# A change to a kernel

A Trainium2 kernel in raw Bass. Each change is traced through the code before it is run; then its result is given, and at the end why.

## The inputs

From the reference program:

~~~python
D_MODEL = 1024
BATCH = 1
SEQ = 256
DEPTH = 2
D_MIX = D_MODEL
HEAD_DIM = 64
RET_HEADS = 4
RET_WIDTH = RET_HEADS * HEAD_DIM
RET_CHUNK = 128
ROPE_BASE = 10000.0
NSA_HEADS = 8
NSA_KV_HEADS = 2
NSA_GROUP = NSA_HEADS // NSA_KV_HEADS
NSA_WIDTH = NSA_HEADS * HEAD_DIM
NSA_KV_WIDTH = NSA_KV_HEADS * HEAD_DIM
CMP_LEN = 32
CMP_STRIDE = 16
SEL_LEN = 64
N_SELECT = 16
WINDOW = 512
NSA_QBLOCK = 64
N_BRANCH = 3
FORCE_SCORE = 1.0e4
LRU_WIDTH = D_MIX - RET_WIDTH - NSA_WIDTH
LRU_BLOCKS = 4
LRU_BLOCK_DIM = LRU_WIDTH // LRU_BLOCKS
CONV_WIDTH = 4
LRU_C = 8.0
DEEPNORM_ALPHA = (2.0 * DEPTH) ** 0.25
DEEPNORM_BETA = (8.0 * DEPTH) ** -0.25
LN_EPS = 1e-5
IN_SIZES = (RET_WIDTH,) * 4 + (NSA_WIDTH,) + (NSA_KV_WIDTH,) * 6 + (NSA_WIDTH, NSA_HEADS * N_BRANCH, LRU_WIDTH, LRU_WIDTH)
D_IN = sum(IN_SIZES)
IN_SPLIT_POINTS = tuple(int(v) for v in np.cumsum(IN_SIZES)[:-1])
N_MIXERS = 2
DSW_GROUPS = ((128, 1), (512, 4), (2048, 16))
DSW_N_GROUPS = len(DSW_GROUPS)
def setup_inputs(seed=0):
    out = dict(first_inputs(seed))
    for name, value in second_inputs(seed + 1).items():
        if name != "x":
            out[name + "_2"] = value
    return out
def setup_inputs(seed=0):
    import zlib
    import numpy as np
    out = dict(_drawn_inputs(seed))
    spreads = {}
    factors = {'nsa_cmp_pos': 4.6,
     'lru_conv_b': 4.727,
     'lru_b_a': 8.0,
     'lru_b_x': 8.0,
     'norm_mix_2': 6.167,
     'norm_ffn_2': 3.516,
     'a_q_gain_2': 8.0,
     'a_k_gain_2': 8.0,
     'b_q_gain_2': 8.0,
     'b_k_gain_2': 8.0}
    for name, (base, spread) in spreads.items():
        noise = np.random.default_rng([zlib.crc32(name.encode()), seed]).standard_normal(out[name].shape)
        drawn = base * np.exp(spread * noise) if base else spread * noise
        out[name] = __import__('jax').numpy.asarray(drawn.astype(out[name].dtype))
    for name, factor in factors.items():
        out[name] = (out[name] * factor).astype(out[name].dtype)
    return out
~~~

## The kernel

This version passes the check below. Parts that the changes do not touch are left out, as marked.

~~~python
import math
from contextlib import ExitStack
import numpy as np
import concourse.bass as bass
from concourse import mybir
S = 256
TT = S // 128
D = 1024
KD = D // 128
HD = 64
LAYERS = 2
D_IN = 3352
D_FF = 4096
RET_HEADS, NSA_HEADS, NSA_GROUPS, DSW_GROUPS, DSW_HEADS, MOBA_HEADS = 4, 8, 2, 3, 8, 16
# ... lines 15 to 24 left out
    half = HD // 2
# ... lines 26 to 55 left out
def build(nc, dram, out):
    F = mybir.dt.float32
# ... lines 58 to 63 left out
    FIRST = {}
    def add_blocks(name, w, row0, rows, col_list, form, use):
        FIRST.setdefault(name, len(BLOCKS))
        for c0, n in col_list:
            BLOCKS.append(dict(w=w, row0=row0, kts=rows // 128, c0=c0, n=n, form=form, use=use,
                               first=True, last=True, act0=0, name=name))
# ... lines 70 to 95 left out
    CHUNKS = [(b, j) for b in range(NB) for j in range(BLOCKS[b]["kts"] // 4)]
    CHUNK0 = [sum(x["kts"] // 4 for x in BLOCKS[:b]) for b in range(NB + 1)]
    RAW = 3
    RING = 4
# ... lines 100 to 107 left out
    def bank(b, half):
        return b - max(f for f in PAIRED if f <= b) if paired(b) else half
    def ready(b, half):
        return 2 * (b - bank(b, half)) + 2 * half + bank(b, half) + 1 if paired(b) else 2 * b + half + 1
    def freed(b, half):
        before = sum(d["last"] for d in BLOCKS[:b])
        return before - bank(b, half) + half + 1 if paired(b) else before + 1
# ... lines 115 to 117 left out
    X0, Y0, X1, Y1, DSW_U, DSW_Y, FFN0_U, MOBA_U, MOBA_Y, FFN1_U = range(10)
# ... lines 119 to 121 left out
    UNIT0 = [0, 16, 32, 40]
# ... lines 123 to 137 left out
    with ctx:
        def sb(name, shape, dt=F):
            return ctx.enter_context(nc.sbuf_tensor(name, shape, dt))
        def sem(name):
            return ctx.enter_context(nc.semaphore(name))
# ... lines 143 to 186 left out
        def cut(at, n, pattern=None, **sizes):
# ... lines 188 to 233 left out
        ps = [ctx.enter_context(nc.psum_tensor(f"ps{i}", [128, 512], F)) for i in (0, 1)]
        ps_mid = ctx.enter_context(nc.psum_tensor("ps_mid", [128, 2560], F))
        ps23, ps4, ps5, ps6 = ps_mid[:, 0:1024], ps_mid[:, 1024:1536], ps_mid[:, 1536:2048], ps_mid[:, 2048:2560]
# ... lines 237 to 247 left out
        acc_free = [sem("acc_free0"), sem("acc_free1")]
# ... lines 249 to 272 left out
        stg_ps = sem("stg_ps")
        stg_a = sem("stg_a")
# ... lines 275 to 296 left out
        ttr_done = sem("ttr_done")
# ... lines 298 to 330 left out
        FOLD_BANK = [ps_mid[:, 512 * i:512 * i + 512] for i in range(5)] + [ps7]
# ... lines 332 to 348 left out
        NEEDS = {"in0": X0, "out0": Y0, "in1": X1, "out1": Y1, "dsw": DSW_U, "dswo": DSW_Y,
                 "up0": FFN0_U, "moba": MOBA_U, "mobao": MOBA_Y, "up1": FFN1_U}
        def bank_of(a, i):
            return act_bank[i]
        def qk_block(b):
            if BLOCKS[b]["name"] == "dsw":
                i = b - FIRST["dsw"]
# ... lines 356 to 361 stand in the diff
            return [(ps5[:, S * c:S * c + S], [0], c) for c in range(2)]
        USED_BY = ["in0", "out0", "in1", "out1", "dsw", "dswo", "up0", "moba", "mobao", "up1"]
        last_block = {}
        for b, d in enumerate(BLOCKS):
            last_block[d["name"]] = b
        def blocks(name):
            return range(FIRST[name], last_block[name] + 1)
        def free_count(b):
            return sum(d["last"] for d in BLOCKS[:b])
# ... lines 371 to 379 left out
            c = CHUNK0[b + 1] - 1 if half else CHUNK0[b]
            return [c + RING] if c + RING < len(CHUNKS) and (half or BLOCKS[b]["kts"] == 8) else []
        HIDDEN0 = {0: 0, 1: 16}
# ... lines 383 to 388 stand in the diff
            if i < 2 and a in (FFN0_U, FFN1_U):
                return early_acts[:, 0, 2 * i:2 * i + 2, :], early_acts[:, 1, 2 * i:2 * i + 2, :]
            return act_hi[:, 2 * i:2 * i + 2, :], act_lo[:, 2 * i:2 * i + 2, :]
        def block_operand(p):
# ... lines 393 to 397 left out
        def _(sp):
# ... lines 399 to 407 left out
            for half in range(2):
                sp.wait_ge(acc_free[half], free_count(NB) - 1)
            sp.dma_start(rows[:, :, 0:512], x[:, :, 0:512]).then_inc(out_done, 16)
            for half in range(2):
                sp.wait_ge(acc_free[half], free_count(NB))
# ... lines 413 to 415 left out
        def _(pool):
            def compression_operands(l):
# ... lines 418 to 432 left out
                for half in range(2):
                    pool.wait_ge(acc_free[half], free_count(b) + 1)
# ... lines 435 to 458 left out
            with nc.allow_non_contiguous_dma(reason="vectors of one element per partition"):
# ... lines 460 to 481 left out
                for u in range(DSW_HEADS + MOBA_HEADS):
                    g = UNIT0[2] + u
                    if u < 4:
                        for half in range(2):
                            pool.wait_ge(acc_free[half], freed(FIRST["dsw"] + 4, half))
                        pool.wait_ge(vec_out, 32)
                    elif DSW_HEADS <= u < DSW_HEADS + 4:
                        for half in range(2):
                            pool.wait_ge(acc_free[half], free_count(FIRST["moba"]))
                    else:
                        pool.wait_ge(ttr_done, g - 4 + 1)
# ... lines 493 to 501 left out
        def _(pe):
            def operand(b, half, k):
# ... lines 504 to 506 left out
                elif name in ("in1", "dsw") and b == FIRST[name]:
                    pe.wait_ge(at_lo, ACT0[NEEDS[name]] + 2 * half + k // 4 + 1)
                elif name in ("out0", "out1") and b == FIRST[name] and half == 0:
                    pe.wait_ge(at_lo, ACT0[NEEDS[name]] + Y_ORDER.index(k) // 2 + 1)
                elif b == FIRST[name] and half == 0:
                    a = NEEDS[name]
                    pe.wait_ge(at_lo, min(ACT0[a] + LRU_CHUNK[a] + k // 2 + 1, ACT0[a + 1]))
            def token_steps(b, half, ks):
# ... lines 515 to 530 stand in the diff
                    if hidden:
                        ah = h_hi[:, d["act0"] + k, 128 * half:128 * half + 128]
                        al = h_lo[:, d["act0"] + k, 128 * half:128 * half + 128]
                    elif d["name"] == "mobao" and k < 4:
                        hi, at_h, lo, at_l = block_operand(k)
                        ah = hi[:, at_h, 128 * half:128 * half + 128]
                        al = lo[:, at_l, 128 * half:128 * half + 128]
                    else:
                        ah = act_hi[:, k, 128 * half:128 * half + 128]
                        al = act_lo[:, k, 128 * half:128 * half + 128]
                    wh, wl = w_hi[:, c % RING, k % 4, 0:n], w_lo[:, c % RING, k % 4, 0:n]
                    pe.matmul(o, ah, wh, start=first, stop=False)
                    pe.matmul(o, ah, wl, start=False, stop=False)
                    mm = pe.matmul(o, al, wh, start=False, stop=last)
                    if k == order[-1]:
                        mm.then_inc(acc_ready, 1)
                    elif half == 1 and k % 4 == 3:
                        mm.then_inc(w_used, 1)
                    yield
            def tokens(b, half, ks):
                for _ in token_steps(b, half, ks):
                    pass
            def feature_steps(b, j):
                d = BLOCKS[b]
                c = CHUNK0[b] + j
                pe.wait_ge(w_lo_done, c + 1)
                for f in range(4):
                    if j == 0 and f % 2 == 0:
                        pe.wait_ge(acc_free[f // 2], freed(b, f // 2) - 1)
                    o = ps[f // 2][:, (f % 2) * S:(f % 2) * S + S]
                    cols = slice(128 * f, 128 * f + 128)
                    for k in range(4 * j, 4 * j + 4):
                        if f == 0 and k % 2 == 0:
                            operand(b, 0, k)
                        wh, wl = w_hi[:, c % RING, k % 4, cols], w_lo[:, c % RING, k % 4, cols]
# ... lines 566 to 571 left out
                        if k == 4 * j + 3:
                            if j == 1 and f % 2 == 1:
                                mm.then_inc(acc_ready, 1)
                            elif j == 0 and f == 3:
                                mm.then_inc(w_used, 1)
                        if k % 2:
                            yield
# ... lines 579 to 582 left out
            def chunk_steps(b, j):
                if BLOCKS[b]["form"] == "feat":
                    yield from feature_steps(b, j)
                else:
                    for half in range(2):
                        yield from token_steps(b, half, range(4 * j, 4 * j + 4))
            def part(b, j, halfway=None):
                if BLOCKS[b]["form"] == "feat":
                    features(b, j, halfway)
                    return
                ks = range(4 * j, 4 * j + 4) if BLOCKS[b]["kts"] == 8 else range(2 * j, 2 * j + 2)
                tokens(b, 0, ks)
                if halfway:
                    halfway()
                tokens(b, 1, ks)
            def pair(b, midway, at, k, halves=(0, 1)):
                for half in halves:
                    for i in range(2):
                        tokens(b + i, half, range(k))
                        if (half, i) == at:
                            midway()
                        tokens(b + i, half, range(k, 8))
            def gemms(name, count=None, halfway=None, after={}):
                for i, b in enumerate(blocks(name)[:count]):
                    if paired(b):
                        if i == 0:
                            pair(b, lambda: normalized_acts((name == "dsw") * 1, 1), (0, 1), 4)
                        continue
                    for j in range(2):
                        part(b, j, halfway=halfway if i == j == 0 else None)
                        if (i, j) in after:
                            after[i, j]()
                    if b == BIAS_BLOCK:
                        bias_vectors()
            def bias_vectors():
# ... lines 618 to 620 left out
                for k in range(4):
                    cols = slice(8 * k, 8 * k + 8) if k < 3 else slice(0, 16)
                    o = (ps23[:, 0:512], ps23[:, 512:1024], ps6, ps7)[k]
                    mm = pe.matmul(o[0:8 if k < 3 else 16, 0:384], relb[:, cols], hot[0:33, k, :], start=True, stop=True)
                mm.then_inc(vec_ps, 1)
            def residual_acts(name, part):
                for t in range(TT):
                    pe.wait_ge(acc_free[t], free_count(last_block[name]) + part)
                    for i in (2 * part, 2 * part + 1):
                        for k in (0, 1):
                            mm = pe.transpose(act_bank[i][:, 128 * (2 * k + t):128 * (2 * k + t) + 128],
                                              x[:, t, 128 * (2 * i + k):128 * (2 * i + k) + 128], ident[:, :])
                        if t == TT - 1:
                            mm.then_inc(at_ps, 1)
            def normalized_acts(l, t):
                pe.wait_ge(ln_norm, TT * l + t + 1)
                for k in range(KD):
# ... lines 638 to 650 left out
            def retained_acts(l):
                pe.wait_ge(ret_done, l + 1)
                pe.wait_ge(ttr_done, UNIT0[l] + 16)
# ... lines 654 to 688 left out
            def nsa_pair_scores(l, p):
# ... lines 690 to 693 left out
                else:
                    pe.wait_ge(ttr_done, UNIT0[l] + 2 * p)
# ... lines 696 to 699 left out
                for e in range(2):
                    pe.matmul(ps23[:, 512 * e:512 * e + S], q[e][:, 128:256], k[e][:, :], start=True, stop=True)
                for e in range(2):
                    mm = pe.matmul(ps23[:, 512 * e + S:512 * e + 384], q[e][:, 0:128], k[e][:, 0:128], start=True, stop=True)
# ... lines 704 to 706 left out
            def nsa_weight_transposes(l, u):
                pe.wait_ge(p_scaled, UNIT0[l] + u + 1)
# ... lines 709 to 728 left out
            def stage_pair(ph, p):
                if p == 0:
                    pe.wait_ge(qk_norm, 8)
                if p == 4:
                    pe.wait_ge(qk_norm, 10)
                for c, (bank, _, _) in enumerate(stage_plan(ph, p)):
                    for t in range(2):
                        mm = pe.transpose(bank[:, 128 * t:128 * t + 128], qkv[:, t, 1024 * c + 128 * p:1024 * c + 128 * p + 128], ident[:, :])
                    mm.then_inc(stg_ps, 1)
            def staged(ph, p):
                s = STG0[ph] + len(stage_plan(ph, p)) * (p + 1)
                pe.wait_ge(stg_a, s // 2)
                pe.wait_ge(stg_d, s // 2)
            def fold(i, n):
                bank = FOLD_BANK[n]
# ... lines 744 to 750 left out
                for j, src in enumerate(folded(n % 2 == 0, i, n // 2)[0]):
                    for t in range(2):
                        mm = pe.transpose(bank[:, S * j + 128 * t:S * j + 128 * t + 128], src[:, t, :], ident[:, :])
                mm.then_inc(fold_ps, 1)
            def dil_pair_scores(p):
# ... lines 756 to 758 left out
                else:
                    pe.wait_ge(ttr_done, UNIT0[2] + 2 * p)
# ... lines 761 to 777 left out
            def dil_transposes(u, g):
                if g:
                    part_emptied(u, g - 1)
                else:
                    pe.wait_ge(p_scaled, UNIT0[2] + u + 1)
# ... lines 783 to 801 left out
            def dilated():
# ... lines 803 to 808 left out
                def ahead(count):
                    for _ in range(count):
                        next(rest)
# ... lines 812 to 821 left out
                for p in range(4):
                    for e in range(2):
                        if p == 0:
                            pe.wait_ge(acc_free[e], free_count(FIRST["dswo"]))
# ... lines 826 to 838 left out
            def block_scores(p):
                staged(3, p)
                if p:
                    pe.wait_ge(ttr_done, UNIT0[3] + 2 * p)
                q = [stage[64 * e:64 * e + 64, p % 2, 0, :] for e in range(2)]
                k = [stage[64 * e:64 * e + 64, p % 2, 1, :] for e in range(2)]
                for e in range(2):
                    pe.matmul(ps23[:, 512 * e:512 * e + S], q[e][:, 128:256], k[e][:, :], start=True, stop=True)
                for e in range(2):
                    mm = pe.matmul(ps23[:, 512 * e + S:512 * e + 384], q[e][:, 0:128], k[e][:, 0:128], start=True, stop=True)
                mm.then_inc(s_ready, 2)
# ... lines 850 to 852 left out
            def block_transposes(u):
                pe.wait_ge(p_scaled, UNIT0[3] + u + 1)
# ... lines 855 to 859 left out
            def block_output(p):
                pe.wait_ge(pair_lo, 4 + max(p - 1, 0))
                if p % 4 == 0:
                    for half in range(2):
                        pe.wait_ge(acc_free[half], freed(FIRST["moba"] + 2 + 3 * (p // 4), half))
# ... lines 865 to 873 left out
            def block_attention():
                f, o = FIRST["moba"], FIRST["mobao"]
                def dense():
                    for b in range(f + 3, f + 6):
# ... lines 878 to 883 stand in the diff
                        next(rest)
                part(f + 2, 0)
                tokens(f + 2, 0, range(4, 8))
                tokens(f + 2, 1, range(4, 6))
                stage_pair(3, 0)
                tokens(f + 2, 1, range(6, 8))
                ahead(1)
# ... lines 891 to 902 stand in the diff
                    if u % 2:
# ... lines 904 to 915 stand in the diff
                if l == 0:
                    pe.wait_ge(vec_sb, 1)
                for c in chunks:
                    if c == 2:
                        pe.wait_ge(k_dup_done, l + 1)
                    for q in range(4):
# ... lines 922 to 924 left out
                        elif c < 4:
# ... lines 926 to 974 left out
            def hybrid(l):
# ... lines 976 to 988 left out
                def ahead(count):
                    for _ in range(count):
                        next(rest)
# ... lines 992 to 1034 left out
        def _(act):
            def split_hi(c):
# ... lines 1037 to 1039 left out
                if c >= RING:
                    was, part = CHUNKS[c - RING]
# ... lines 1042 to 1050 left out
            def take(b, half):
# ... lines 1052 to 1059 left out
                if d["use"] == "proj":
                    dst = proj if d["name"].startswith("in") else qkv
                    act.activation(dst[:, half, d["c0"]:d["c0"] + n], ps[at][:, 0:n], ACT.Copy,
                                   scale=1.0 if dst is proj else rstd[:, 0, half:half + 1]).then_inc(acc_free[at], 1)
                if d["use"] == "window":
                    act.activation(proj[:, half, d["c0"]:d["c0"] + 256], ps[at][:, 0:256], ACT.Copy)
                    act.activation(gate_c[:, half, :], ps[at][:, 256:280], ACT.Tanh, scale=0.5).then_inc(acc_free[at], 1)
                if d["use"] == "gate":
                    act.activation(nsa_gate(half), ps[at][:, :], ACT.Tanh, scale=0.5).then_inc(tanh_done, 1)
                if d["use"] == "qk":
# ... lines 1070 to 1075 left out
                    act.activation(squares[:, half, :], ps[at][:, :], ACT.Square).then_inc(acc_free[at], 1)
                if d["use"] == "lru":
                    act.activation(lru_T[:, 2 * half:2 * half + 2, :].rearrange("p c n -> p (c n)"), ps[at][:, :], ACT.Copy).then_inc(acc_free[at], 1)
                if d["use"] == "relu2":
# ... lines 1080 to 1083 left out
                    act.activation(y[:, 0, 512 * (g % 2):512 * (g % 2) + 512], ps[at][:, :], ACT.Relu).then_inc(acc_free[at], 1)
# ... lines 1085 to 1115 left out
            def splits(b, half):
                for c in split_after(b, half):
                    split_hi(c)
            def gemms(name, count=None, begin=None, also={}):
                for i, b in enumerate(blocks(name)[:count]):
                    if paired(b):
                        if i == 0:
                            after_pair(b, begin)
                        continue
                    for half in range(2):
                        after_half(b, half, also.get((i, half)))
                    if b == BIAS_BLOCK:
                        bias_vectors()
# ... lines 1129 to 1135 left out
            def acts_hi(a, kts, gain=None, chunks=None, free=True):
                if a and free:
                    act.wait_ge(acc_ready, 2 * last_block[USED_BY[a - 1]] + 2)
                for i in range(kts // 2) if chunks is None else chunks:
                    act.wait_ge(at_ps, TRANS0[a] + i + 1)
                    to = operands(a, i)[0]
                    if gain is None:
                        act.activation(to.rearrange("p k n -> p (k n)"), bank_of(a, i)[:, :], ACT.Copy).then_inc(at_hi, 1)
                    else:
                        for k in range(2):
                            ins = act.activation(to[:, k, :], act_bank[i][:, S * k:S * k + S], ACT.Copy,
                                                 scale=norm_g[:, gain, 2 * i + k:2 * i + k + 1])
                        ins.then_inc(at_hi, 1)
# ... lines 1149 to 1169 left out
            def units(ph, n, hooks={}, start=None, front={}):
                weights = nsa_weights if ph < 2 else lambda u: block_P[:, u % 4, :]
                PT = nsa_PT if ph < 2 else big_PT
                def staged(p):
                    plan = stage_plan(ph, p)
                    for i, (bank, gs, c) in enumerate(plan):
                        if c == 0:
                            act.wait_ge(stg_ps, stage_count(ph, p, i))
                            g = gs[0]
                            act.activation(stage[:, p % 2, 2 * g:2 * g + 2 * len(gs):2, :],
                                           bank[:, 0:S * len(gs)].rearrange("p (g n) -> p g n", n=S), ACT.Copy,
                                           scale=qk_gain[:, 1:2]).then_inc(stg_a, 1)
                def softmax(u):
                    gu = UNIT0[ph] + u
                    act.wait_ge(ttr_done, gu + 1)
# ... lines 1185 to 1194 left out
                if start == "stage":
                    staged(0)
                if start == "first":
                    softmax(0)
                if start == "second":
                    softmax(1)
                    staged(1)
# ... lines 1202 to 1204 left out
                if start == "next":
                    staged(1)
                if start == "second pair":
# ... lines 1208 to 1211 left out
                for u in range(n):
                    if ph == 3 and u and u % 2 == 0:
                        pair_high(u // 2 - 1)
                    transposed(u)
                    if ph == 3 and u in BLOCK_STAGED:
# ... lines 1217 to 1223 stand in the diff
                        hooks[u]()
            def dil_high(p):
                act.wait_ge(pair_ps, p + 1)
                act.activation(act_hi[:, p, :], ps7[:, S * (p % 2):S * (p % 2) + S], ACT.Copy).then_inc(pair_hi, 1)
            def dilated():
# ... lines 1229 to 1234 left out
                def softmax(u):
                    gu = UNIT0[2] + u
                    act.wait_ge(ttr_done, gu + 1)
# ... lines 1238 to 1279 left out
            def pair_high(p):
                act.wait_ge(pair_ps, 4 + p + 1)
                if p == 4:
                    act.wait_ge(acc_ready, 2 * last_block["moba"] + 2)
                hi, at, _, _ = block_operand(p)
                act.activation(hi[:, at, :], pair_bank[p % 2][:, 0:S], ACT.Copy).then_inc(pair_hi, 1)
            def block_attention():
                f = FIRST["moba"]
                after_half(f + 2, 0)
                units(3, MOBA_HEADS, start="stage")
                take(f + 2, 1)
# ... lines 1291 to 1296 stand in the diff
                    splits(f + 4, 1)
                units(3, MOBA_HEADS, {0: lambda: splits(f + 3, 0), 1: lambda: splits(f + 3, 1), 2: lambda: splits(f + 4, 0), 3: lambda: take(f + 4, 0), 4: lambda: splits(f + 4, 1), 6: lambda: splits(f + 5, 0), 8: lambda: take(f + 5, 0), 9: lambda: splits(f + 5, 1)},
                      front={1: lambda: take(f + 3, 1), 4: lambda: take(f + 4, 1), 9: lambda: take(f + 5, 1)})
                pair_high(7)
            def nsa_transposed(l, c):
                act.wait_ge(stg_ps, STG0[l] + c + 1)
                at, k = ((0, 2), None, (4, 2), None, (8, 2))[c]
                act.activation(nT[:, at:at + k, :].rearrange("p c n -> p (c n)"), nsa_bank[c][:, 0:S * k], ACT.Copy,
                               scale=HD ** -0.5 if c == 0 else 1.0).then_inc(stg_a, 1)
            def hybrid(l):
                gemms(f"in{l}", 2)
# ... lines 1308 to 1316 left out
                units(l, 16, start="both")
                units(l, 16, start="second pair")
                def retention_gate():
                    for half in range(2):
                        act.wait_ge(acc_free[half], free_count(b + 5))
                    act.activation(y[:, :, 0:256], proj[:, :, COL["rg"]:COL["rg"] + 256], ACT.Tanh, scale=0.5).then_inc(tanh_done, 1)
                def hook1():
                    take(b + 1, 0)
                    take(b + 1, 1)
                def hook4():
# ... lines 1327 to 1392 left out
            def lru_operand(l):
                act.wait_ge(lru_y, l + 1)
                act.wait_ge(acc_ready, 2 * last_block[f"in{l}"] + 2)
                act.activation(act_hi[:, 6:8, :].rearrange("p c n -> p (c n)"), lru_w[:, 1, :, :].rearrange("p c n -> p (c n)"), ACT.Copy).then_inc(at_hi, 1)
            def square_sums(i):
                if i:
                    for half in range(2):
                        act.wait_ge(acc_free[half], free_count(FIRST[("", "up0", "moba", "up1")[i]]))
# ... lines 1401 to 1410 left out
            acts_hi(X0, KD, chunks=(0, 1))
            split_hi(0)
            acts_hi(X0, KD, chunks=(2, 3))
# ... lines 1414 to 1423 left out
            gemms("dsw", 6, begin=lambda: square_sums(0))
            dilated()
            gemms("dswo", also={(1, 0): lambda: acts_hi(FFN0_U, KD, 2, (0, 1), False)})
            gemms("up0", also={(0, 0): lambda: residual_rest(FFN0_U, 2, 1)})
            gemms("down0", also={(7, 0): lambda: acts_hi(MOBA_U, KD, 1, (0, 1), False)})
            gemms("moba", 2, also={(0, 0): lambda: residual_rest(MOBA_U, 1, 2)})
            block_attention()
            gemms("mobao", also={(1, 0): lambda: acts_hi(FFN1_U, KD, 3, (0, 1), False)})
            gemms("up1", also={(0, 0): lambda: residual_rest(FFN1_U, 3, 3)})
            gemms("down1")
        @block.vector
        def _(dve):
            steps = [0]
# ... lines 1437 to 1475 left out
            def take(b, half):
# ... lines 1477 to 1480 left out
                at = bank(b, half)
                if d["use"] in ("deepnorm", "residual"):
                    dve.wait_ge(acc_ready, ready(b, half))
                    r = x[:, half, d["c0"]:d["c0"] + n]
                    if d["use"] == "deepnorm":
                        dve.scalar_tensor_tensor(out=r, in0=r, scalar=ALPHA, in1=ps[at][:, 0:n],
# ... lines 1487 to 1493 stand in the diff
                    dve.scalar_tensor_tensor(out=nsa_gate(half), in0=nsa_gate(half), scalar=1.0, in1=ps[at][:, :],
                                             op0=ALU.add, op1=ALU.mult).then_inc(acc_free[at], 1)
                if d["name"] == "moba" and d["use"] == "qk" and half == 1:
                    key = b - 1 in (FIRST["moba"], FIRST["moba"] + 3)
                    for t in range(TT):
                        dve.wait_ge(acc_free[bank(b, t)], freed(b, t))
# ... lines 1500 to 1505 left out
                elif d["use"] == "qk" and half == 1:
                    for t in range(TT):
                        dve.wait_ge(acc_free[bank(b, t)], freed(b, t))
# ... lines 1509 to 1515 left out
                if d["use"] == "relu2":
                    l = int(d["name"][-1])
                    g = HIDDEN0[l] + 2 * (b - FIRST[d["name"]]) + half
                    dve.wait_ge(acc_free[at], freed(b, half))
                    r = y[:, 0, 512 * (g % 2):512 * (g % 2) + 512]
                    dve.tensor_tensor(y[:, 1, 512 * (g % 2):512 * (g % 2) + 512], r, r, ALU.mult).then_inc(h_done, 1)
            def block_roots():
                heads = [spread(rstd[:, i, 0:1], [(0, 2), (1, 2), (0, 8)]) for i in range(2)]
                sums, o = block_st[:, 5, :], block_st[:, 6, :]
                done(dve.tensor_tensor(sums.rearrange("p (a t h) -> p a t h", a=2, t=2), sums.rearrange("p (a t h) -> p a t h", a=2, t=2), heads[1], ALU.mult))
                rsqrt(sums, 1.0 / HD, 1e-6, o)
# ... lines 1527 to 1538 left out
            def after_half(b, half, also=None):
# ... lines 1540 to 1569 left out
            def splits(b, half):
                for c in split_after(b, half):
                    split_lo(c)
            def gemms(name, count=None, begin=None, also={}):
                for i, b in enumerate(blocks(name)[:count]):
                    if paired(b):
                        if i == 0:
                            after_pair(b, begin)
                        continue
                    if name == "dsw":
                        splits(b, 0)
                        take(b - 1, 1)
                        splits(b, 1)
                        continue
                    for half in range(2):
                        after_half(b, half, also.get((i, half)))
# ... lines 1586 to 1607 left out
            def acts_lo(a, kts, gain=None, chunks=None):
                for i in range(kts // 2) if chunks is None else chunks:
                    dve.wait_ge(at_hi, ACT0[a] + LRU_CHUNK[a] + i + 1)
                    hi, lo = operands(a, i)
                    if gain is None:
                        flat = "p k n -> p (k n)"
                        dve.tensor_tensor(lo.rearrange(flat), bank_of(a, i)[:, :],
                                          hi.rearrange(flat).bitcast(F), ALU.subtract).then_inc(at_lo, 1)
                    else:
                        for k in range(2):
                            ins = dve.scalar_tensor_tensor(
                                out=lo[:, k, :], in0=act_bank[i][:, S * k:S * k + S],
                                scalar=norm_g[:, gain, 2 * i + k:2 * i + k + 1], in1=hi[:, k, :].bitcast(F),
                                op0=ALU.mult, op1=ALU.subtract)
                        ins.then_inc(at_lo, 1)
# ... lines 1623 to 1625 left out
            def rotate():
                half = HD // 2
                def part(v, c0, e):
                    base = v[:, :, c0 + half * e:c0 + half * e + 1]
                    return spread(base, [(v.ap[1][0], 2), (HD, 8), (1, half)])
# ... lines 1631 to 1637 left out
            def units(ph, n, hooks={}, start=None):
                weights = nsa_weights if ph < 2 else lambda u: block_P[:, u % 4, :]
                PT = big_PT
                def staged(p):
                    plan = stage_plan(ph, p)
                    for i, (bank, gs, c) in enumerate(plan):
                        if c == 1:
                            dve.wait_ge(stg_ps, stage_count(ph, p, i))
                            if ph == 3:
                                dve.wait_ge(stg_a, STG0[ph] // 2 + p + 1)
                            g = gs[0]
                            dve.tensor_copy(stage[:, p % 2, 2 * g + 1:2 * g + 2 * len(gs):2, :],
                                            bank[:, 0:S * len(gs)].rearrange("p (g n) -> p g n", n=S)).then_inc(stg_d, 1)
                def logits(u):
# ... lines 1652 to 1661 left out
                    s1, s0 = [ps23[:, 512 * (u % 2) + a:512 * (u % 2) + b] for a, b in ((0, S), (S, 384))]
                    dve.tensor_tensor_reduce(out=weights(u)[:, 0:S], in0=s1, in1=m1, scale=-1.0, scalar=3.0e38,
                                             op0=ALU.add, op1=ALU.min, accum_out=ttr[:, u % 4, 1:2])
                    dve.tensor_tensor_reduce(out=weights(u)[:, S:384], in0=s0, in1=m0, scale=-1.0, scalar=3.0e38,
                                             op0=ALU.add, op1=ALU.min, accum_out=ttr[:, u % 4, 0:1]).then_inc(ttr_done, 1)
                def scaled(u):
                    gu = UNIT0[ph] + u
                    r, p = rden[:, u % 4, :], weights(u)
                    dve.wait_ge(p_ready, gu + 1)
                    done(dve.reciprocal(r, den[:, gu % 16, :]))
                    dve.tensor_scalar(p[:, 0:S], p[:, 0:S], r[:, 1:2], None, ALU.mult)
                    dve.tensor_scalar(p[:, S:384], p[:, S:384], r[:, 0:1], None, ALU.mult).then_inc(p_scaled, 1)
                def gated_pair(u):
                    gu = UNIT0[ph] + u
                    r = rden[:, u % 4:u % 4 + 2, :]
                    dve.wait_ge(p_ready, gu + 2)
                    done(dve.reciprocal(r, den[:, gu % 16:gu % 16 + 2, :]))
                    for e in range(2):
                        p, h = weights(u + e), 2 * (u // 4) + e
                        at = 3 * h + 1 + u // 2 % 2
                        for t, a, o in ((1, 0, S), (0, S, 384)):
                            ins = dve.tensor_scalar(p[:, a:o], p[:, a:o], r[:, e, t:t + 1], gate_c[:, t, at:at + 1], ALU.mult, ALU.mult)
                        ins.then_inc(p_scaled, 1)
# ... lines 1685 to 1688 left out
                if start == "stage":
                    staged(0)
                if start == "first":
                    logits(0)
                if start == "second":
                    logits(1)
                    staged(1)
                if start == "both":
                    logits(0)
                    logits(1)
                if start == "scaled":
                    scaled(0)
                if start == "next":
# ... lines 1702 to 1708 stand in the diff
                    return
                for u in range(n):
                    if ph == 3 and u and u % 2 == 0:
                        pair_low(u // 2 - 1)
# ... lines 1713 to 1719 stand in the diff
                        scaled(u + 1)
                        scaled(u + 2)
                    if ph < 2 and u % 2 and u + 2 < n:
                        gated_pair(u + 1)
                    if ph == 3 and u in BLOCK_STAGED:
                        staged(BLOCK_STAGED[u])
# ... lines 1726 to 1735 left out
            def dilated():
# ... lines 1737 to 1741 left out
                def logits(u):
                    gu = UNIT0[2] + u
# ... lines 1744 to 1752 left out
                    ins.then_inc(ttr_done, 1)
                def scaled(u):
                    gu = UNIT0[2] + u
                    r, p = rden[:, u % 4, :], dil_P[:, u % 4, :]
                    dve.wait_ge(p_ready, gu + 1)
                    done(dve.reciprocal(r, den[:, gu % 16, :]))
                    dve.tensor_scalar(p[:, 0:768], p[:, 0:768], r[:, 1:2], None, ALU.mult)
                    dve.tensor_scalar(p[:, 768:1152], p[:, 768:1152], r[:, 0:1], None, ALU.mult).then_inc(p_scaled, 1)
# ... lines 1761 to 1772 left out
                scaled(0)
                scaled(1)
# ... lines 1775 to 1777 left out
                scaled(2)
                for p in range(4):
# ... lines 1780 to 1790 left out
                    if p == 0:
                        scaled(3)
                        logits(4)
                    if p == 1:
                        scaled(4)
                        scaled(5)
                    if p == 2:
                        logits(7)
                        scaled(6)
                        scaled(7)
                dil_low(3)
                splits(f + 8, 1)
            def block_attention():
                f = FIRST["moba"]
                after_half(f + 2, 0)
                units(3, MOBA_HEADS, start="stage")
                take(f + 2, 1)
                units(3, MOBA_HEADS, start="both")
# ... lines 1809 to 1814 stand in the diff
                def hook4():
                    take(f + 4, 1)
                    block_norms(f + 4)
                units(3, MOBA_HEADS, {1: hook1, 2: lambda: splits(f + 3, 1), 3: lambda: splits(f + 4, 0), 4: hook4, 5: lambda: splits(f + 4, 1), 7: lambda: splits(f + 5, 0), 10: lambda: splits(f + 5, 1)})
                pair_low(7)
            def pair_low(p):
                hi, at_h, lo, at_l = block_operand(p)
                dve.wait_ge(pair_hi, 4 + p + 1)
                dve.tensor_tensor(lo[:, at_l, :], pair_bank[p % 2][:, 0:S], hi[:, at_h, :].bitcast(F), ALU.subtract).then_inc(pair_lo, 1)
# ... lines 1824 to 1834 left out
            def centred_values(l):
                for half in range(2):
                    dve.wait_ge(acc_free[half], free_count(FIRST[f"out{l}"]))
# ... lines 1838 to 1898 left out
            def hybrid(l):
# ... lines 1900 to 1905 left out
                for half in range(2):
                    dve.wait_ge(acc_free[half], free_count(b + 1))
# ... lines 1908 to 1913 left out
                def hook1():
# ... lines 1915 to 1931 left out
                def hook10():
                    for half in range(2):
                        dve.wait_ge(acc_free[half], free_count(b + 4))
# ... lines 1935 to 1970 left out
            def lru_conv(l, c):
                dve.wait_ge(acc_free[0], free_count(FIRST[f"in{l}"] + 4) + 1)
# ... lines 1973 to 2008 left out
            def deepnorm(l, t, c):
                b = FIRST[f"out{l}"] + c
                take(b, t)
                dve.wait_ge(acc_free[c], freed(b, t))
                done(dve.bn_stats(bn[:, t, 6 * c:6 * c + 6], x[:, t, 512 * c:512 * c + 512]))
            def layer_norm(l):
                b = FIRST[f"out{l}"]
                dve.wait_ge(ln_in, 64 * (l + 1))
                if l:
                    dve.tensor_tensor(ln_fs, ln_f, spread(norm_g[:, 0, 0:1], [(0, 2), (1, KD)]), ALU.mult).then_inc(ln_fs_done, 1)
# ... lines 2019 to 2037 left out
            def normalized_split(l, t):
                a = (X1, DSW_U)[l]
                for i in (2 * t, 2 * t + 1):
                    scaled = y[:, i % 2, 0:512].rearrange("p (k n) -> p k n", n=128)
# ... lines 2042 to 2044 left out
                    dve.tensor_tensor(lo, scaled, hi.bitcast(F), ALU.subtract).then_inc(at_lo, 1)
# ... lines 2046 to 2055 left out
            acts_lo(X0, KD, chunks=(0, 1))
            split_lo(0)
            acts_lo(X0, KD, chunks=(2, 3))
# ... lines 2059 to 2063 left out
            gemms("dsw", 6, begin=lambda: rms(0))
            dilated()
            gemms("dswo", also={(1, 0): lambda: acts_lo(FFN0_U, KD, 2, (0, 1))})
            gemms("up0", also={(0, 0): lambda: residual_rest(FFN0_U, 2, 1)})
            gemms("down0", also={(7, 0): lambda: acts_lo(MOBA_U, KD, 1, (0, 1))})
            gemms("moba", 2, also={(0, 0): lambda: residual_rest(MOBA_U, 1, 2)})
            block_attention()
            gemms("mobao", also={(1, 0): lambda: acts_lo(FFN1_U, KD, 3, (0, 1))})
            gemms("up1", also={(0, 0): lambda: residual_rest(FFN1_U, 3, 3)})
            gemms("down1")
def kernel(**inputs):
    import concourse.bacc as bacc
    from concourse.bass_utils import run_bass_kernel_spmd
    nc = bacc.Bacc("TRN2", target_bir_lowering=False, num_devices=1)
# ... lines 2078 to 2086 left out
~~~

## The check

Each version is built for the chip and then run in the instruction-level simulator with its race detector on. The run must end, and the outputs must be finite and agree with the reference within bounds. A version can fail by a data race, a semaphore race, a deadlock, NaN or inf, wrong values, a read of memory that it has not written, or a refusal by the build. The simulator fills memory that was never written with NaN and refuses most reads of bytes that still belong to an earlier tile.

## Change 1, to the kernel above

~~~diff
--- before.py
+++ after.py
@@ -356,6 +356,8 @@
                 return i, sq[i]
             i = (0, 1, None, 2, 3, None)[b - FIRST["moba"]]
             return 6 + i, sq[6 * (i % 2)]
+        def sums(b, half):
+            return ps23[:, 512 * half:512 * half + 512] if b == FIRST["mobao"] + 1 else ps[bank(b, half)]
         def t_bank(ph, u, g):
             return ps[u % 2] if ph == 2 else ps4
         def stage_plan(ph, p):
@@ -383,6 +385,7 @@
         AHEAD_A = [2, 1] + [1, 1] * 6 + [0, 0]
         AHEAD_B = [3, 0] + [3, 3] * 6 + [0, 2]
         BLOCK_STAGED = {0: 2, 2: 3, 5: 4, 6: 5, 8: 6, 10: 7}
+        BLOCK_SCORES = {1: 2, 3: 3, 6: 4, 7: 5, 9: 6, 11: 7}
         BLOCK_A = [3, 2, 3, 3, 1, 1, 2, 1, 1, 0, 0, 1, 0, 1, 0, 0]
         BLOCK_B = [3, 4, 3, 3, 2, 2, 2, 2, 2, 1, 1, 0, 1, 0, 1, 0]
         def operands(a, i):
@@ -515,16 +518,18 @@
                 d = BLOCKS[b]
                 n = d["n"]
                 hidden = d["name"].startswith("down")
-                o = ps[bank(b, half)][:, 0:n]
+                o = sums(b, half)[:, 0:n]
                 order = tiles(b, half)
                 for k in ks:
                     c = CHUNK0[b] + k // 4
                     first, last = d["first"] and k == order[0], d["last"] and k == order[-1]
-                    if first and freed(b, half) > 1:
+                    if first and b == FIRST["mobao"] + 1:
+                        pe.wait_ge(ttr_done, UNIT0[3] + MOBA_HEADS)
+                    elif first and freed(b, half) > 1:
                         pe.wait_ge(acc_free[bank(b, half)], freed(b, half) - 1)
                     if half == 0 and k == [t for t in order if t // 4 == k // 4][0]:
                         pe.wait_ge(w_lo_done, c + 1)
-                    if b in (FIRST["dswo"], FIRST["mobao"]) and half == 0:
+                    if b in (FIRST["dswo"], FIRST["mobao"]):
                         pe.wait_ge(pair_lo, 4 * (d["name"] == "mobao") + k + 1)
                     elif k % 2 == 0:
                         operand(b, half, k)
@@ -878,6 +883,8 @@
                         for j in range(2):
                             yield from chunk_steps(b, j)
                     yield from chunk_steps(o, 0)
+                    yield from token_steps(o + 1, 0, range(0, 4))
+                    yield from token_steps(o + 1, 1, range(0, 4))
                 rest = dense()
                 def ahead(count):
                     for _ in range(count):
@@ -891,12 +898,12 @@
                 block_scores(0)
                 ahead(1)
                 stage_pair(3, 1)
-                ahead(6)
+                ahead(3)
+                block_scores(1)
+                ahead(3)
                 for u in range(MOBA_HEADS):
                     ahead(BLOCK_A[u])
                     block_transposes(u)
-                    if u % 2 == 0 and u // 2 + 1 < 8:
-                        block_scores(u // 2 + 1)
                     if u in BLOCK_STAGED and u != 5:
                         stage_pair(3, BLOCK_STAGED[u])
                     ahead(BLOCK_B[u])
@@ -904,12 +911,22 @@
                         block_output(u // 2)
                     if u == 5:
                         stage_pair(3, 4)
+                    if u in BLOCK_SCORES:
+                        block_scores(BLOCK_SCORES[u])
+                    if u in (11, 13):
+                        for half in range(2):
+                            tokens(o, half, (u // 2 - 1,))
                 for _ in rest:
                     pass
-                part(o, 1)
-                part(o + 1, 0)
+                for half in range(2):
+                    tokens(o, half, (6,))
+                tokens(o + 1, 0, (4, 5))
+                for half in range(2):
+                    tokens(o, half, (7,))
+                tokens(o + 1, 0, (6, 7))
+                tokens(o + 1, 1, (4,))
                 residual_acts("mobao", 0)
-                part(o + 1, 1)
+                tokens(o + 1, 1, (5, 6, 7))
             def nsa_transposes(l, chunks, before):
                 for half in range(2):
                     pe.wait_ge(acc_free[half], free_count(FIRST[f"in{l}"] + before))
@@ -1217,7 +1234,7 @@
                         staged(BLOCK_STAGED[u])
                     if u in front:
                         front[u]()
-                    if u + 3 < n and u % 2 == 0 and (u or ph == 3):
+                    if u + 3 < n and u % 2 == 0 and u:
                         softmax(u + 2)
                         softmax(u + 3)
                     if u in hooks:
@@ -1291,6 +1308,7 @@
                 units(3, MOBA_HEADS, start="both")
                 units(3, MOBA_HEADS, start="next")
                 splits(f + 2, 1)
+                units(3, MOBA_HEADS, start="second pair")
                 take(f + 3, 0)
                 def hook7():
                     take(f + 5, 0)
@@ -1487,7 +1505,7 @@
                                                  op0=ALU.mult, op1=ALU.add).then_inc(acc_free[at], 1)
                     else:
                         w = rstd[:, 1, half:half + 1] if d["name"].startswith("down") else 1.0
-                        dve.scalar_tensor_tensor(out=r, in0=ps[at][:, 0:n], scalar=w, in1=r,
+                        dve.scalar_tensor_tensor(out=r, in0=sums(b, half)[:, 0:n], scalar=w, in1=r,
                                                  op0=ALU.mult, op1=ALU.add).then_inc(acc_free[at], 1)
                 if d["use"] == "gate":
                     dve.wait_ge(tanh_done, 3 * int(d["name"][-1]) + half + 1)
@@ -1702,7 +1720,8 @@
                     staged(1)
                     scaled(1)
                 if start == "second pair":
-                    gated_pair(0)
+                    if ph < 2:
+                        gated_pair(0)
                     logits(2)
                     logits(3)
                 if start:
@@ -1713,7 +1732,7 @@
                     transposed(u)
                     if ph < 2 and u == 8:
                         gated_output(ph, 0)
-                    if u % 2 == 0 and u + 3 < n and (u or ph == 3):
+                    if u % 2 == 0 and u + 3 < n and u:
                         logits(u + 2)
                         logits(u + 3)
                     if ph == 3 and u % 2 and u + 2 < n:
@@ -1809,6 +1828,7 @@
                 splits(f + 2, 1)
                 units(3, MOBA_HEADS, start="scaled")
                 units(3, MOBA_HEADS, start="next")
+                units(3, MOBA_HEADS, start="second pair")
                 def hook1():
                     splits(f + 3, 0)
                     take(f + 3, 1)
~~~

### Trace

1. The hunks, in order.
- `sums(b, half)`: block `mobao`+1 accumulates in `ps23` (two banks of `ps_mid`), the others in `ps[...]`.
- `BLOCK_SCORES = {1:2, 3:3, 6:4, 7:5, 9:6, 11:7}`: when the PE issues scores. `BLOCK_A` and `BLOCK_B` are unchanged.
- `token_steps`: output through `sums`; first-tile wait on `ttr_done` for o+1; `pair_lo` wait for both halves of block o.
- `dense()`: appends o+1 tiles 0..3 for both halves.
- Before the loop: `ahead(6)` becomes `ahead(3)`, `block_scores(1)`, `ahead(3)`.
- In the loop: scores moved; at u = 11 and 13, `tokens(o, half, (u // 2 - 1,))`. The tail is reordered.
- ACT and DVE `units`: units 2 and 3 go to a "second pair" call; no softmax or logits at u = 0.
- DVE `take`: the residual reads `sums`. `gated_pair(0)` only for ph < 2.

2. New home of o+1. `ps23` is also written by `block_scores` and read by `logits`. The first tile waits `ttr_done >= UNIT0[3] + MOBA_HEADS` = 40 + 16 = 56. The last logits, unit 15, raises it to 56, and every score matmul precedes on the same PE queue. Each half has its own 512-column bank. Could this wait be reached before `block_scores(7)`, which feeds logits 14 and 15? It depends on the step count of `dense`, taken next.

3. Steps of `dense`. A token chunk yields once per k and half: 2 × 4 = 8. A feature chunk yields at odd k: 4 × 2 = 8. Blocks f+3, f+4 and f+5 with two chunks each give 48 steps. Chunk 0 of o is steps 49..56: half 0 with k = 0..3 is 49..52, half 1 with k = 0..3 is 53..56. The o+1 steps are 57..64.
Steps handed out: before the loop 1 + 1 + 3 + 3 = 8; `BLOCK_A` sums to 19 and `BLOCK_B` to 27, so 54 in all. The o+1 steps therefore run only in `for _ in rest`, after `block_scores(7)` at u = 11. The `ttr_done` wait closes without a deadlock.

4. Scores and logits. `block_scores(p)` waits `ttr_done >= 40 + 2p`. p = 1 needs 42, from "both". p = 2 at u = 1 needs 44, from "second pair". p = 3 at u = 3 needs 46, from `logits(4)`, `logits(5)` at DVE u = 2, whose scores came at PE u = 1. p = 6 at u = 9 needs 52, from logits 10 and 11 at DVE u = 8; their scores came at u = 7. p = 7 at u = 11 needs 54, from logits 12 and 13 at DVE u = 10; their scores came at u = 9. No cycle shows. The ACT body of "second pair" is partly left out, so its ph = 3 behaviour cannot be checked.

5. Stage slots p % 2. Pair 4 is staged at u = 5 over pair 2, whose scores were issued at u = 1 and whose logits ran at u = 2. Pair 5 at u = 6 replaces pair 3, whose scores came at u = 3 and logits at DVE u = 4. Pair 6 at u = 8 replaces pair 4, scores and logits at u = 6. Pair 7 at u = 10 replaces pair 5, scores u = 7 and logits u = 8. Each reader finished first.

6. The early tiles of o. At u = 11 the tile is 11 // 2 - 1 = 4, at u = 13 it is 5. Has each half started its accumulation by then? Running totals through u = 11: `BLOCK_A` 3+2+3+3+1+1+2+1+1+0+0+1 = 18; `BLOCK_B` 3+4+3+3+2+2+2+2+2+1+1+0 = 25; with the 8 before the loop, 51. So steps 49, 50 and 51 of o are issued: half 0 with k = 0, 1, 2. Half 1 has no tile yet.

7. Half 0 at u = 11: k = 4 with `start=False` adds after k = 0 has started the group, and k = 3 comes at step 52. Addition order is harmless there.
Half 1 at u = 11: k = 4 goes to `ps[1]` with `start=first`, and `first` needs `k == order[0]`. The body of `tiles` is left out, but the passing code issues half 1 of o as k = 0..3 and then 4..7, so a correct start there means `order[0]` is 0. Hence k = 4 has `start=False`, landing in `ps[1]` over the old result of f+5.

8. When does half 1, k = 0 follow? u = 12 gives 0 + 1, total 52: half 0, k = 3. u = 13 gives `ahead(BLOCK_A[13])` = 1, total 53: half 1, k = 0, with `start=True`. The Trainium skill's PSUM page states that a first matmul clears the written bits and overwrites. The k = 4 product in `ps[1]` is discarded. Tile 4 is not issued again: u = 13 issues 5, and the tail issues 6 and 7. Half 1 of block o thus lacks one of its eight contraction tiles, attention features 512..639, for tokens 128..255 and that block's 512 output columns.

9. Does that early write also race with the ACT read of f+5 from `ps[1]`, since the `acc_free` wait is taken only for the first tile? `block_output(4)` at PE u = 9 executes `pe.wait_ge(acc_free[half], freed(FIRST["moba"] + 2 + 3, half))` for both halves, that is, until f+5 is released. Steps issued before it are 8 + 17 + 24 = 49, past the 48 of the dense blocks. That wait on the same queue closes the race.

10. Operand of k = 4: the wait is `pair_lo >= 4 + 4 + 1` = 9, raised by `pair_low(4)` at DVE u = 10, fed by `block_output(4)` at PE u = 9. No hang. Weights: chunk 1 of o is split by `splits(f + 4, 1)` at hooks 4 (ACT) and 5 (DVE), before it is needed.

11. Ring and counts. The two chunks of o and the two of o+1 fill the ring of 4. o+1 chunk 0 is split by `splits(f + 5, 0)` and chunk 1 by `splits(f + 5, 1)`, both inside the units. `w_used` rises for o chunk 0 and then for o+1 chunk 0, in chunk order. `acc_ready` rises for o half 0, o half 1, o+1 half 0, o+1 half 1, as `ready` counts. In the tail, o+1 half 0 takes 4, 5 and then 6, 7, and half 1 takes 4 and then 5, 6, 7: all present.

12. Weighing. Races and waits examined close on printed lines. The loss of tile k = 4 in half 1 follows from program order on the PE, so it occurs on every schedule. The partial sum is finite and every semaphore still reaches its count, so if nothing else stops the run, it should end with a finite but wrong residual stream for the second token tile. A whole eighth of the contraction goes missing ahead of the last feed-forward layer, which should exceed the bounds. The forecast is wrong values; the remaining doubt lies in the left-out `tiles` and the ACT "second pair" lines.

Verdict before the run: it gives wrong values (chance of passing: 5 in 100).

### Result

The version failed with a data race.

~~~text
PsumBankConflict: PSUM bank conflict (core 0): Activation READ(ps_mid) and the earlier PE WRITE(ps_mid) both use PSUM bank 5, partitions 0-31, and nothing orders them: the earlier instruction is PE instruction #3789 and engine Activation is only synchronized with PE instructions through #3776.
Prior Instruction I-4859 :  PE Matmult out=[dt.float32@ps_mid_set+1920:[[2560, 128], [1, 128]]] in=[dt.float32@ident_set:[[128, 128], [1, 128]], dt.float32@area_set+6272:[[19008, 128], [1, 128]]] start_tensor_calc=True stop_tensor_calc=True is_transpose=True tile_size=(128, 128) tile_position=(0, 0)  update:S[stg_ps]++1
Current Instruction I-7393 : ACT Activation wait:S[stg_ps]>=26 out=[dt.float32@area_set+10240:[[19008, 128], [1, 256]]] in=[dt.float32@ps_mid_set+1536:[[2560, 128], [1, 256]], 0, dt.float32@qk_gain_set+1:[[2, 128], [1, 1]], 0] func=ActivationFunctionType.Copy  update:S[stg_a]++1
~~~

## Trying a fix

The message: Activation reads `ps_mid` columns 1536-1791, `ps5`, after `stg_ps>=26`; PE #3789 transposes into column 1920 of that bank, beyond the synchronized #3776. Likely 26 is pair 4's full count. The change moved `block_scores(4)`, whose `staged(3, 4)` waits for the copies, from before `stage_pair(3, 5)` at u = 6 to after it. From #3776, two token steps (six matmuls), likely three block transposes and four stage transposes give #3789. Step 5 checked slots, not the bank. Pair 5 must wait for pair 4's copies on both engines; waiting in the loop keeps the moved scores and guards its other stagings. Separately, steps 6 to 8 found tile 4 of half 1 issued after 51 steps, before step 53 starts its sum; `BLOCK_B[11]` must supply two more.

~~~diff
--- before.py
+++ after.py
@@ -388,5 +388,5 @@
         BLOCK_SCORES = {1: 2, 3: 3, 6: 4, 7: 5, 9: 6, 11: 7}
         BLOCK_A = [3, 2, 3, 3, 1, 1, 2, 1, 1, 0, 0, 1, 0, 1, 0, 0]
-        BLOCK_B = [3, 4, 3, 3, 2, 2, 2, 2, 2, 1, 1, 0, 1, 0, 1, 0]
+        BLOCK_B = [3, 4, 3, 3, 2, 2, 2, 2, 2, 1, 1, 2, 1, 0, 1, 0]
         def operands(a, i):
             if i < 2 and a in (FFN0_U, FFN1_U):
@@ -906,4 +906,5 @@
                     block_transposes(u)
                     if u in BLOCK_STAGED and u != 5:
+                        staged(3, BLOCK_STAGED[u] - 1)
                         stage_pair(3, BLOCK_STAGED[u])
                     ahead(BLOCK_B[u])
~~~

Pair 5's transposes now follow both copies of pair 4; these come at u = 5 on ACT and DVE and need nothing later from PE. By u = 11, 53 steps start half 1 before tile 4; step 52 needs `pair_lo` 8, which `block_output(5)` needs there too. The loop total becomes 56, so `mobao`+1 still starts after the last scores. The left-out `act_bank` may still overlap `ps23` in the tail. Chance of passing: 77 in 100.

The patched version failed with a data race.

~~~text
PsumBankConflict: PSUM bank conflict (core 0): PE WRITE(ps_mid) and the earlier DVE READ(ps_mid) both use PSUM bank 3, partitions 0-31, and nothing orders them: the earlier instruction is DVE instruction #993 and engine PE is only synchronized with DVE instructions through #992. Two engines may not access one 2048-byte PSUM bank within the same 32-partition quadrant at the same time, reads included and whether or not their bytes overlap (here partitions 0-127 on DVE and 0-127 on PE): the bank is one single-ported RAM per partition and the hardware does not arbitrate. On trn2 the NEFF runs to completion and NRT reports TRAINIUM_NC_ERROR_TYPE_PSUM_COLLISION (NRT_EXEC_COMPLETED_WITH_ERR, code 1004), a colliding read can return corrupted data and a colliding Activation or DVE write is mostly dropped; measured for every pairing of a PE write, an Activation read or write and a DVE read or write in one block, clean across quadrants and across banks. Order the two with a semaphore wait, or put them on different banks. (neuron-cc's scheduler fences such pairs, in a pass concourse does not run
~~~

### A second try, on top of the first

The `ps5` conflict is not reported again; another fault shows, and no values are judged. The message is cut before its instruction lines. `ps_mid` begins at bank 2, so bank 3 is `ps23` columns 512-1023, where the change put half 1 of `mobao`+1. DVE #993 is likely that half's `take`; #992 is likely the `take` of half 0. `residual_acts("mobao", 1)` waits `acc_free[0]`, then transposes t = 0 into `act_bank[2]` and `act_bank[3]`, one of them likely bank 3, before it waits `acc_free[1]`. With half 1 in `ps[1]` that order was safe. Both waits must precede the first transpose; that keeps the new accumulator. The helper is the place, as `at_ps` rises only at t = 1.

~~~diff
--- before.py
+++ after.py
@@ -632,4 +632,5 @@
                 for t in range(TT):
                     pe.wait_ge(acc_free[t], free_count(last_block[name]) + part)
+                for t in range(TT):
                     for i in (2 * part, 2 * part + 1):
                         for k in (0, 1):
~~~

With both residual reads released before any transpose, the next writer of bank 3 follows DVE's read. The wait on `acc_free[1]` stood in the same call already, and no engine can be told of the t = 0 transposes before t = 1, so no deadlock is added. The identity of #993 and the banks of `act_bank` remain inferred, and wrong values could still appear once the race is gone. Chance of passing: 77 in 100.

The patched version passed the check.

The run confirms that the three edits of the two tries together end the reported races and give accepted values; none was tested alone, and the patched version was not run on a chip. The `act_bank` layout and #993 stayed guesses, and the call `residual_acts("mobao", 1)` stands on left-out lines. The wait that the first try added in the loop orders only pair 5 anew: pairs 2, 3, 6 and 7 already had it from their score calls, and pair 4 is staged outside that branch. "The loop total becomes 56" counts the 8 steps before the loop; the loop hands out 48. The second try's "Both waits must precede the first transpose" is stricter than the inferred fault needs: only the t = 0 transposes into bank 3 had to follow DVE's half 1 read. The helper now holds back every t = 0 transpose, also in any other call of it, and all of those calls but `residual_acts("mobao", 0)` stand on left-out lines.

## Why change 1 failed

Within a 32-partition quadrant, a PSUM bank may be used by one engine at a time: the Trainium skill's PSUM page says that a PE write and an ACT or VectorE access to one bank and quadrant must be ordered, whatever the columns. If the two overlap in time on a chip, the collision raises an error and can give wrong data. The score call's wait had protected the single staging bank; unordered, pair 5 may also overwrite pair 4 before it is copied. An accumulator moved into `ps23` needs its release awaited by that bank's next writer.

The trace in hindsight. Step 5 left out the deciding hazard. Its "Pair 5 at u = 6 replaces pair 3 ... Each reader finished first" holds for the SBUF slots `p % 2`, but it did not check the PSUM source `ps5`, of which there is a single copy. Listing `staged(3, p)` against each `stage_pair` shows `block_scores(p - 1)` first for pairs 2, 3, 4, 6 and 7, and not for pair 5.

Step 2 followed the earlier users of `ps23` up to the first tile of `mobao`+1, and not the next writer after DVE's `take`, where the second race likely lay. Step 12 is false where it expects the run to end with wrong values: it took the races it had examined for all of them, a race was reported, and no values were judged.

The fault of steps 6 to 8, half 1 of `mobao` taking k = 4 before k = 0, recounts correctly: 8 + 18 + 25 = 51 steps through u = 11. It rests on `order[0]` being 0, and its wrong values were not seen in a run.

To carry over. When a call that contains a wait is moved later in a queue, list what else that wait protected; here it held back the next write to a single PSUM staging bank, while the SBUF destination had two slots. When an accumulator moves to another bank, check that bank's next writer as well as its last reader.
